# A change to a kernel

A Trainium2 kernel in raw Bass. Each change is traced through the code before it is run; then its result is given, and at the end why.

## The inputs

From the reference program:

~~~python
D_MODEL = 1024
BATCH = 1
SEQ = 256
DEPTH = 1
HEAD_DIM = 64
N_HEADS_MOBA = 8
N_HEADS_FOX = 8
MOBA_WIDTH = N_HEADS_MOBA * HEAD_DIM
FOX_WIDTH = N_HEADS_FOX * HEAD_DIM
MIX_WIDTH = MOBA_WIDTH + FOX_WIDTH
IN_WIDTH = 3 * MOBA_WIDTH + 3 * FOX_WIDTH + N_HEADS_FOX
MOBA_BLOCK = 256
MOBA_TOPK = 3
MOBA_QCHUNK = 64
FOX_QBLOCK = 128
N_BUCKETS = 32
MAX_DISTANCE = 128
N_MEM = 256
XATTN_HEADS = 4
XATTN_HEAD_DIM = D_MODEL // XATTN_HEADS
PEER_HEADS = 8
PEER_NKEYS = 128
PEER_N_EXPERTS = PEER_NKEYS * PEER_NKEYS
PEER_TOPK = 16
PEER_DKEY = 128
PEER_TOKEN_CHUNK = 128
EPS = 1e-6
NEG_INF = -1e30
kernel_name = "hymba_moba_fox_peer_layer"
_drawn_inputs = setup_inputs
def setup_inputs(seed: int = 0) -> dict:
    key = jax.random.key(seed)
    ks = jax.random.split(key, 24)
    nrm = lambda k, shape, s: jax.random.normal(k, shape, jnp.float32) * s
    gain = lambda k, shape: 1.0 + 0.01 * jax.random.normal(k, shape, jnp.float32)
    L = DEPTH
    return {
        "x": nrm(ks[0], (BATCH, SEQ, D_MODEL), 1.0),
        "mem": nrm(ks[1], (BATCH, N_MEM, D_MODEL), 1.0),
        "norm_mix": gain(ks[2], (L, D_MODEL)),
        "w_in": nrm(ks[3], (L, D_MODEL, IN_WIDTH), D_MODEL ** -0.5),
        "b_forget": 2.0 + 0.1 * jax.random.normal(ks[4], (L, N_HEADS_FOX), jnp.float32),
        "rel_bias": nrm(ks[5], (N_BUCKETS, N_HEADS_MOBA), 0.5),
        "g_moba_out": gain(ks[6], (L, MOBA_WIDTH)),
        "g_fox_out": gain(ks[7], (L, FOX_WIDTH)),
        "w_out": nrm(ks[8], (L, MIX_WIDTH, D_MODEL), MIX_WIDTH ** -0.5),
        "norm_xattn": gain(ks[9], (L, D_MODEL)),
        "norm_mem": gain(ks[10], (L, D_MODEL)),
        "w_xq": nrm(ks[11], (L, D_MODEL, D_MODEL), D_MODEL ** -0.5),
        "w_xk": nrm(ks[12], (L, D_MODEL, D_MODEL), D_MODEL ** -0.5),
        "w_xv": nrm(ks[13], (L, D_MODEL, D_MODEL), D_MODEL ** -0.5),
        "w_xo": nrm(ks[14], (L, D_MODEL, D_MODEL), D_MODEL ** -0.5),
        "norm_ffn": gain(ks[15], (L, D_MODEL)),
        "w_peer_query": nrm(ks[16], (L, D_MODEL, PEER_HEADS * PEER_DKEY), D_MODEL ** -0.5),
        "peer_subkeys_1": nrm(ks[17], (L, PEER_HEADS, PEER_NKEYS, PEER_DKEY // 2), (PEER_DKEY // 2) ** -0.5),
        "peer_subkeys_2": nrm(ks[18], (L, PEER_HEADS, PEER_NKEYS, PEER_DKEY // 2), (PEER_DKEY // 2) ** -0.5),
        "peer_expert_down": nrm(ks[19], (L, PEER_N_EXPERTS, D_MODEL), D_MODEL ** -0.5),
        "peer_expert_up": nrm(ks[20], (L, PEER_N_EXPERTS, D_MODEL), PEER_HEADS ** -0.5),
        "norm_final": gain(ks[21], (D_MODEL,)),
    }
def setup_inputs(seed=0):
    import zlib
    import numpy as np
    out = dict(_drawn_inputs(seed))
    spreads = {}
    factors = {'norm_mix': 3.129,
     'g_moba_out': 5.164,
     'g_fox_out': 5.415,
     'norm_xattn': 8.0,
     'norm_mem': 8.0,
     'norm_ffn': 35.944,
     'norm_final': 30.019}
    for name, (base, spread) in spreads.items():
        noise = np.random.default_rng([zlib.crc32(name.encode()), seed]).standard_normal(out[name].shape)
        drawn = base * np.exp(spread * noise) if base else spread * noise
        out[name] = __import__('jax').numpy.asarray(drawn.astype(out[name].dtype))
    for name, factor in factors.items():
        out[name] = (out[name] * factor).astype(out[name].dtype)
    return out
~~~

## The kernel

This version passes the check below. Parts that the changes do not touch are left out, as marked.

~~~python
import math
from contextlib import ExitStack
import numpy as np
import concourse.bass as bass
from concourse import mybir
P = 128
D = 1024
SEQ = 256
T = SEQ // P
M = 256
KC = D // P
HD = 64
NH = 8
BLK = 512
XH_N, XHD = 4, 256
PH, PK = 8, 16
NKEY = 128
N_BUCKETS, MAX_DISTANCE = 32, 128
EPS = 1e-6
NEG = -1e30
W_SLOTS = 6
MEM_SLOT = 5
HC = BLK // 2
NS = 12
DMA_SCRATCH = 4096
NB = 2
SIDE_END = 149
RINGS = ((0, 7), (49, 8), (81, 10), (101, 12), (SIDE_END, 8))
RING = RINGS[-1][1]
FIRST_LOOPED, LOOPED = 11, 4
LAG = 4
SPT = PH * PK
FDIST = 384
GAINS = 40
XH_W = 2 * T * D + GAINS
# ... lines 36 to 49 left out
def hybrid_layer(nc, A, out, bias_scratch):
    f32, i32, u32, f32r = mybir.dt.float32, mybir.dt.int32, mybir.dt.uint32, mybir.dt.float32r
    ALU, ACT, AX = mybir.AluOpType, mybir.ActivationFunctionType, mybir.AxisListType
# ... lines 53 to 57 left out
    SLOT = dict(zip(blocks, (0, 1, 2, 3, 4, 0, 1, 2, 3, 4, 0, 1, 2, 3, 4, MEM_SLOT)))
    NTH = {key: [k for k in blocks if SLOT[k] == SLOT[key]].index(key) + 1 for key in blocks}
    BEFORE = {key: [k for k in blocks if SLOT[k] == SLOT[key]][NTH[key] - 2] for key in blocks if NTH[key] > 1}
    halves = [(name, b, i) for name, b in blocks[:10] for i in range(2)]
    HN = {key: q for q, key in enumerate(halves)}
    def half_job(q):
        name, b, i = halves[q]
        return {"w_xk": ("mK", b, i), "w_xv": ("mV", b, i), "w_in": ("wina" if b in (2, 5) else "winv", b, i)}[name]
    def HN_of(st):
        return HN[({"mK": "w_xk", "mV": "w_xv"}[st[0]], st[1], st[2])]
    def quarters(name, t, i):
        return [(name, t, i, part) for part in range(4)]
    def high(q):
        return [("high", q, 0)] if q < len(halves) else []
    def low(q):
        return [("low", q, 0)] if q < len(halves) else []
    def pair(name, t, p):
        return [(name, t, 2 * p), (name, t, 2 * p + 1)] if p < NH else []
    def whole_pair(t, p, between=()):
        return pair("PT", t, p) + pair("S", t, p + 1) + list(between) + pair("O", t, p)
    W_HALVES = 12
    main = [("first", 0, j) for j in range(4)] + [("second", 0, j) for j in range(2)] + [half_job(0)]
# ... lines 80 to 85 left out
    beside = {3: [("bias", 0, 0), ("f_parts", 0, 0)], 4: [("forget", 0, 0)], 5: [("root_m", 0, 0), ("root_m", 0, 1)],
              6: [("turn", 1, 0), ("fexp", 0, 0)], 7: [("spread", 1, 0)], 8: [("fsum", 0, 0)],
              9: [("m_parts", 0, 0)], 10: [("m_parts", 0, 1)]}
    for q in range(3, W_HALVES):
        ahead = q + 2 if q < W_HALVES - 1 else len(halves)
        main += high(ahead) + [half_job(q)] + low(ahead) + beside.get(q, [])
    fill = sum([quarters(*half_job(q)) for q in range(W_HALVES, len(halves) - 1)], [])
    main += pair("S", 0, 0) + high(W_HALVES + 1)
    late = low(W_HALVES + 1)
    for p in range(NH):
        now = fill[:4 - p % 2]
        fill = fill[len(now):]
        main += now[:2] + pair("PT", 0, p) + pair("S", 0, p + 1)
# ... lines 99 to 102 left out
        main += late + now[2:3] + pair("O", 0, p) + now[3:]
        late = []
        for st in now[2:]:
            if st[3] == 3:
                main += high(HN_of(st) + 2)
                late += low(HN_of(st) + 2)
        main += {4: [("o_out", 0, 0), ("o_root", 0, 0), ("o_scale", 0, 0)],
                 6: [("oT", 0, 0)]}.get(p, [])
    main += late + [("o_out", 0, 1), ("o_root", 0, 1)]
    wout, xq = [quarters("wout", 0, b) for b in range(2)], [quarters("xq", 0, b) for b in range(2)]
    last = quarters(*half_job(len(halves) - 1))
    main += wout[0][:2] + pair("S", 1, 0) + wout[1][:2] + [("o_scale", 0, 1), ("oT", 0, 1)]
    main += whole_pair(1, 0, wout[0][2:3]) + wout[0][3:] + whole_pair(1, 1, wout[1][2:3]) + wout[1][3:]
    main += last[:1] + [("xT", 0, 0)] + last[1:2] + [("xT", 0, 1), ("root_x", 0, 0)]
    main += xq[0][:1] + whole_pair(1, 2, xq[0][1:2]) + [("rstd_x", 0, 0)]
    main += last[2:] + whole_pair(1, 3, xq[0][2:3]) + xq[0][3:]
    main += xq[1][:1] + [("xS", 0, 0)] + xq[1][1:2] + [("xS", 0, 1), ("xnorm", 0, 0)]
    main += xq[1][2:3] + whole_pair(1, 4, [("xPT", 0, 0), ("xnorm", 0, 1)] + xq[1][3:]) + [("xPT", 0, 1), ("xO", 0, 0)]
    main += whole_pair(1, 5, [("xS", 0, 2)]) + [("xO", 0, 1), ("xnorm", 0, 2)]
# ... lines 122 to 141 left out
    HURRIED = (("wq_next", 0, 0), ("sc_next", 0, 0), ("sc_next", 0, 1), ("wq", 0, 0), ("sc", 0, 0), ("sc", 0, 1))
    OWN = ("root_x", "rstd_x", "xnorm", "square_p", "root_p", "rstd_p")
    def after_slot(n, products):
        own = []
        for i, (at, st) in enumerate(slots):
            if products and isinstance(at, tuple):
                own += [(i, st + (part,)) for part, when in enumerate(at) if when == n]
            elif products:
                own += [(i, st + (None,))] if at == n else []
            else:
                last = at[-1] if isinstance(at, tuple) else at
                own += [(i, st)] if (last if st[0] in OWN else last + (1 if st in HURRIED else LAG)) == n else []
        own.sort(key=lambda e: (e[1][0] in ("xPT",), e[0]))
        return [st for _, st in own]
    def buffer(n):
        since, size = [r for r in RINGS if r[0] <= n][-1]
        return (n - since) % size
    def diag_of(n):
        return (n - SIDE_END) % RING if n >= SIDE_END else (n - SIDE_END) % NS
    LOOP_AT = (FIRST_LOOPED - 1) * PK - 10
    LOOP_END = LOOP_AT + LOOPED * PK
    def dot_of(n):
        return LOOP_AT + (n - LOOP_AT) % PK if LOOP_AT <= n < LOOP_END else n
    def users(n):
        return [m for m in range(n) if buffer(m) == buffer(n)]
    FREED_BY = {3: ("wout", 1, 1), 5: ("wout", 1, 0), 7: ("xq", 1, 1), 9: ("xO", 1, XH_N - 1), 11: ("xo", 1, 1)}
    def block_heads(name, t, b):
        if name.endswith("_first"):
            return range(1)
        if name.endswith("_next"):
            return range(1, 2)
        return range(2 if t == 0 and b == 0 else 4 * b, 4 * b + 4)
    TOP = ("keys", "key places", "keys out", "more keys", "more key places", "candidates", "sums", "sum places",
# ... lines 175 to 177 left out
        for j, part in enumerate(TOP):
# ... lines 179 to 185 left out
    def whole(steps, part):
        return [st[:3] for st in steps if len(st) == 3 or st[3] in (None, part)]
# ... lines 188 to 196 left out
    MN = {key: n for n, key in enumerate(m_jobs)}
    VN = {key: n for n, key in enumerate(v_jobs)}
    AN = {key: n for n, key in enumerate(a_jobs)}
    ctx = ExitStack()
    with ctx:
        def sb(name, shape, dt=f32):
            return ctx.enter_context(nc.sbuf_tensor(name, shape, dt))
        def pb(name, shape, dt=f32):
            return ctx.enter_context(nc.psum_tensor(name, shape, dt))
        def sem(name):
            return ctx.enter_context(nc.semaphore(name))
        first = ExitStack()
        with first:
            W_r, SPARE_r, QKVB_r, XH_r, SG_r, diag_r = [
                first.enter_context(nc.sbuf_tensor(name + "_r", shape, f32r))
                for name, shape in (("weights", [P, W_SLOTS, KC * BLK]), ("spare", [P, 4, D]), ("qkvb", [P, 8, D]),
                                    ("x_and_h", [P, XH_W]), ("scaled_gffn", [P, 2, D]), ("diag", [P, NS, P]))]
        W = sb("weights", [P, W_SLOTS, KC * BLK])
        SPARE = sb("spare", [P, 4, D])
        QKVB = sb("qkvb", [P, 8, D])
        XH = sb("x_and_h", [P, XH_W])
        SG = sb("scaled_gffn", [P, 2, D])
        diag = sb("diag", [P, NS, P])
        Q, K = [QKVB[:, 2 * i:2 * i + 2, :].rearrange("p a (c t x) -> p (a c) t x", t=T, x=P) for i in range(2)]
        V = QKVB[:, 4:6, :]
        B = QKVB[:, 6:8, :].rearrange("p a (h x) -> p (a h) x", h=4)
        gcol = XH[:, 2 * D:2 * D + GAINS]
        X = [XH[:, 0:D], XH[:, 3 * D + GAINS:XH_W]]
        HTpage = [XH[:, D:2 * D], XH[:, 2 * D + GAINS:3 * D + GAINS]]
        HT = [h.rearrange("p (c x) -> p c x", c=KC) for h in HTpage]
        KM = sb("mem_k", [P, KC, M])
        VM = sb("mem_v", [P, 2, D])
        XS = SG[:, 0, :]
        XQ = XS[:, :].rearrange("p (c x) -> p c x", c=KC)
        gffn = SG[:, 1, :]
        ident = sb("ident", [P, P])
        FM = sb("fox_mask", [P, SEQ])
        Ssb = sb("s_sb", [P, 2, SEQ])
        spare_row = sb("spare_row", [P, 2 * D])
        both = spare_row[:, 0:D].rearrange("p (a x) -> p a x", a=4)
        Pr, PT = both[:, 0:2, :], both[:, 2:4, :]
        XPr = sb("x_probs", [P, 2, M])
        XPT = sb("x_probs_t", [P, 2, M])
        skT = sb("subkeys_t", [P, PH, NKEY])
        wf = sb("w_forget", [P, KC, NH])
# ... lines 242 to 269 left out
        IDX = sb("expert_idx", [P, 3, PK], i32)
        GATE = sb("gates", [P, 3, PK])
# ... lines 272 to 282 left out
        ROWS = [QKVB[:, 2 * i:2 * i + 2, :].rearrange("p a x -> p (a x)") for i in range(NB)]
# ... lines 284 to 286 left out
        w_query = [of.rearrange("p a x -> p (a x)").rearrange("p (k c) -> p k c", k=KC)
                   for of in (SPARE[:, :, :], QKVB[:, 4:8, :])]
        def wslot(name, b):
            return SLOT[(name, b)]
        def wblk(name, b):
            return W[:, wslot(name, b), :].rearrange("p (k c) -> p k c", k=KC)
        SALL = [XH[:, 0:2 * D], W[:, wslot("w_xq", 1), 0:2 * D]]
        head_scores = FM[:, :]
        QR = [XS[:, :].rearrange("p (h x) -> p h x", h=PH),
              W[:, wslot("w_xq", 0), 0:D].rearrange("p (h x) -> p h x", h=PH)]
        gfin = sb("gfin", [P, D])[:, :]
        spread_of = [XPr[:, w, :] for w in range(2)]
        ones, turned = XPT[:, 0, 0:P], XPT[:, 1, :].rearrange("p (t x) -> p t x", t=T)
        brow = Pr[0:NH, :, :].rearrange("p a x -> p (a x)")[:, 0:FDIST]
        onehot = Ssb[0:N_BUCKETS + 1, :, :].rearrange("p a x -> p (a x)")[:, 0:FDIST]
        YS = X
        WH_r = [SPARE_r[:, 2 * i:2 * i + 2, :].rearrange("p a x -> p (a x)").rearrange("p (k c) -> p k c", k=KC)
# ... lines 304 to 310 left out
        M_cols, ML_r = [of[:, 1, :].rearrange("p (k x) -> p k x", k=KC) for of in (MEMS, MEMS_r)]
        def half_block(q, of):
            wname, b, half = halves[q]
            return of[:, wslot(wname, b), :].rearrange("p (h k c) -> p h k c", h=2, k=KC)[:, half, :, :]
# ... lines 315 to 320 left out
        YP = [y, v_pair]
        HP = [hp, a_pair]
        v_full, v_free = sem("v_full"), sem("v_free")
# ... lines 324 to 329 left out
        ld_sk, ld_rel, ld_wf, ld_gffn, ld_gfin = (sem("ld_sk"), sem("ld_rel"), sem("ld_wf"), sem("ld_gffn"),
                                                  sem("ld_gfin"))
# ... lines 332 to 334 left out
        w_full = [sem(f"w_full{i}") for i in range(W_SLOTS)]
# ... lines 336 to 339 left out
        xs_done = sem("xs_done")
        brow_out, ld_bias = sem("brow_out"), sem("ld_bias")
        table_touched, touch_ready = sem("table_touched"), sem("touch_ready")
        sums_zero = sem("sums_zero")
        fz, fe, fe1, fl, nc_ready = sem("fz"), sem("fe"), sem("fe1"), sem("fl"), sem("nc_ready")
        high_ready, low_ready = sem("high_ready"), sem("low_ready")
        mh_ready, ml_ready, hh_ready, hl_ready = sem("mh_ready"), sem("ml_ready"), sem("hh_ready"), sem("hl_ready")
        p_ready, o_full = sem("p_ready"), sem("o_full")
        o_raw = sem("o_raw")
        xmax, xp = sem("xmax"), sem("xp")
        top_in, top_exp, idx_ready, gate_ready = sem("top_in"), sem("top_e"), sem("idx_ready"), sem("gate_ready")
        row_in = [sem(f"row_in{i}") for i in range(max(size for _, size in RINGS))]
        scores_in, idx_staged, idx_copied, inverse_in = (sem("scores_in"), sem("idx_staged"), sem("idx_copied"),
# ... lines 353 to 361 left out
        def bank_of(key):
            if key in MN:
                return mb[MN[key] % 2]
            return vb[VN[key] % 2] if key in VN else ab[AN[key] % 2]
        def full(key):
            if key in MN:
                return m_full, MN[key] + 1
            return (v_full, VN[key] + 1) if key in VN else (a_full, AN[key] + 1)
        def freed(key):
            if key in MN:
                by_vector = key[0] in ("wout", "mK")
                return (m_added if by_vector else m_free,
                        len([k for k in m_jobs[:MN[key] + 1] if (k[0] in ("wout", "mK")) == by_vector]))
            return (v_free, VN[key] + 1) if key in VN else (a_free, AN[key] + 1)
        roots = [st for st in ordered if st[0] in ("root_m", "root_h", "o_root", "root_x", "root_p")]
        roots += [("root_y", 0, 0)]
        BY_STEPS = [st for st in roots if st[1] == 1 and st[0] in ("root_x", "root_p")] + [("root_y", 0, 0)]
        SUMS = {key: n + 1 for n, key in enumerate(roots)}
        SQ = {key: n + 1 for n, key in enumerate(st for st in roots if st not in BY_STEPS)}
        scales = [st for st in whole(main, 3) + [st for _, st in slots]
                  if st[0] in ("scale_m", "scale_h", "o_scale")]
        XN = {key: n + 1 for n, key in enumerate(scales)}
        SN = {key[1:]: n for n, key in enumerate(st for st in main if st[0] == "S")}
        def col(name, t, i):
            return {"root_m": i, "root_h": 2 + t, "o_root": 4 + 2 * t + i, "root_x": 8 + 2 * t,
                    "root_p": 9 + 2 * t, "root_y": 12}[name]
# ... lines 388 to 390 left out
        LAST = T * SPT - 1
# ... lines 392 to 394 left out
        def rms(name, t):
            return stat[:, col(name, t, 0):col(name, t, 0) + 1]
        MEM = [MEMS[:, 0, m * D:(m + 1) * D] for m in range(2)]
        block = ctx.enter_context(nc.Block())
        @block.sync
        def _(sp):
            def used_up(name, b):
                if name == "w_out":
                    return full(("wout", 1, b))
                return full(half_job(HN[(name, b, 1)]))
            def load_block(name, b):
                key = (name, b)
                if key in BEFORE:
                    sp.wait_ge(*used_up(*BEFORE[key]))
                sp.dma_start(W[:, SLOT[key], :], A[name][b]).then_inc(w_full[SLOT[key]], 16)
            slot, some = SLOT[("w_in", 0)], KC // 2 * HC
            pieces = (XH[:, 2 * D:2 * D + GAINS + 2 * SEQ], HTpage[1][:, 2 * SEQ:4 * SEQ], HTpage[0])
# ... lines 412 to 421 left out
            sp.dma_start(W[:, slot, 2 * some:4 * some], A["w_in"][blocks[1][1]][:, 2 * some:4 * some])\
                .then_inc(w_full[slot], 16)
            load_block(*blocks[2])
            sp.wait_ge(rel_one, 1)
# ... lines 426 to 440 left out
                sp.dma_start(B[:, h, :], toeplitz).then_inc(ld_bias, 16)
            for name, b in (("w_xk", 1), ("w_xv", 0), ("w_xv", 1)):
                load_block(name, b)
            sp.dma_start(skT[:, :, :], A["subkeys_cols"]).then_inc(ld_sk, 16)
            load_block("w_out", 0)
            load_block("w_out", 1)
            sp.wait_ge(*full(("wina", 5, 1)))
            sp.dma_start(gffn[:, :], A["norm_ffn"][0:1, :].broadcast_to([P, D])).then_inc(ld_gffn, 16)
            load_block("w_xq", 0)
            load_block("w_xq", 1)
            sp.wait_ge(*full(("mV", 1, 1)))
            load_block("w_xo", 0)
            load_block("w_xo", 1)
            for b in range(2):
                if b == 1:
                    sp.wait_ge(o_full, 2 * T)
                sp.dma_start(w_query[b].rearrange("p k c -> p (k c)"), A["w_peer_query"][b]).then_inc(ld_query[b], 16)
# ... lines 458 to 467 left out
        def _(pool):
            def link(ins, n):
                ins.then_inc(pool_ch, 1)
                pool.wait_ge(pool_ch, n)
# ... lines 472 to 478 left out
            pool.affine_select(out=FM[:], in_=FM[:], compare_op=ALU.is_ge, fill=NEG, base=P,
                               pattern=[[-1, SEQ]], channel_multiplier=1).then_inc(fm_ready, 1)
            pool.memset(diag_r[:, 0:6, :].bitcast(f32), 0.0).then_inc(sums_zero, 1)
            pool.iota(iota16[:], [[1, PK]], base=0, channel_multiplier=0,
                      allow_small_or_imprecise_dtypes=True).then_inc(io_ready, 1)
# ... lines 484 to 488 left out
            for n in range(T * SPT):
# ... lines 490 to 500 left out
                elif buffer(n) in FREED_BY:
                    pool.wait_ge(*full(FREED_BY[buffer(n)]))
                if n < LAST - 1:
                    pool.indirect_dma_start(ROWS[buffer(n)], None, expert_rows,
# ... lines 505 to 515 left out
        def _(act):
# ... lines 517 to 519 left out
            def square(key, src, junk):
                norm_n[0] += 1
                n = col(*key)
                nc.scalar.activation(junk, src, ACT.Square, scale=D ** -0.5 if key in BY_STEPS else 1.0,
                                     accum_out=stat[:, n:n + 1]).then_inc(sum_done, 1)
            def root(key, src, junk, width):
                square(key, src, junk)
                root_of_sum(key, width)
            def root_of_sum(key, width):
                n = col(*key)
                if key in BY_STEPS:
                    return
                act.wait_ge(sum_done, norm_n[0])
                nc.scalar.activation(stat[:, n:n + 1], stat[:, n:n + 1], ACT.Sqrt, bias=eps[:, 0:1],
                                     scale=1.0 / width).then_inc(sq_done, 1)
            def job(key):
                act.wait_ge(*full(key))
                return bank_of(key)
            def step(name, t, i):
# ... lines 539 to 547 left out
                elif name == "bias":
                    src = job(key)
                    act.copy(brow, src[0:NH, 0:FDIST]).then_inc(a_free, 1)
                    act.wait_ge(a_free, AN[key] + 1)
                    act.dma_start(bias_scratch, brow.unsqueeze(1).broadcast_to([NH, P, FDIST])).then_inc(brow_out, 16)
                elif name == "mV":
                    src = job(key)
# ... lines 555 to 559 left out
                elif name == "m_parts":
                    act.wait_ge(ld_mem_cols, 16)
                    for k in range(4 * i, 4 * i + 4):
                        act.mul(MH_r[:, k, :], M_cols[:, k, :], gcol[:, 24 + k:25 + k]).then_inc(mh_ready, 1)
                elif name == "first":
                    own = slice(2 * i, 2 * i + 2)
                    act.wait_ge(ld_cols[min(i, 2)], 16)
                    for k in range(2 * i, 2 * i + 2):
                        act.mul(HH_r[:, k, :], H_cols[k], gcol[:, k:k + 1]).then_inc(hh_ready, 1)
                    act.wait_ge(w_first[min(i, 2)], 16)
                    act.copy(WH_r[0][:, own, :], half_block(0, W)[:, own, :]).then_inc(first_high, 1)
                elif name == "second":
                    own = slice(4 * i, 4 * i + 4)
                    act.wait_ge(w_full[SLOT[blocks[0]]] if i else w_tail, 16)
                    act.copy(WH_r[1][:, own, :], half_block(1, W)[:, own, :]).then_inc(first_high, 1)
                elif name == "spread":
                    src = job(key)
                    act.copy(spread_of[t], src[:, 0:SEQ]).then_inc(m_free, 1)
                elif name == "high":
                    wname, b, half = halves[t]
                    if t == 2:
                        act.wait_ge(w_second, 16)
                    else:
                        act.wait_ge(w_full[SLOT[(wname, b)]], 16 * NTH[(wname, b)])
                    act.wait_ge(*full(half_job(t - 2)))
                    act.copy(WH_r[t % 2], half_block(t, W)).then_inc(high_ready, 1)
                elif name == "sqrt_table":
                    nc.scalar.activation(stat[:, 15:16], eps[:, 0:1], ACT.Sqrt)
                elif name == "f_parts":
                    act.wait_ge(ld_wf, 32)
                    act.copy(wfh[:, :, :], wf[:, :, :]).then_inc(hh_ready, 1)
                elif name == "fexp":
                    act.wait_ge(fz, 1)
# ... lines 593 to 603 left out
                elif name == "S":
                    n, nk = SN[(t, i)], (t + 1) * P
                    act.wait_ge(v_free, VN[key] + 1)
                    if n >= 2:
                        prev = [k for k, v in SN.items() if v == n - 2][0]
                        act.wait_ge(a_full, AN[("PT",) + prev] + 1)
                    nc.scalar.activation(Pr[:, n % 2, 0:nk], Ssb[:, n % 2, 0:nk], ACT.Exp,
                                         bias=nmx[:, n % 2:n % 2 + 1], scale=-1.0,
                                         accum_out=rsum[:, t, i:i + 1]).then_inc(p_ready, 1)
                elif name == "PT":
                    src, n, nk = job(key), SN[(t, i)], (t + 1) * P
                    act.copy(PT[:, n % 2, 0:nk], src[:, 0:nk]).then_inc(a_free, 1)
                elif name == "o_root":
                    act.wait_ge(o_raw, 2 * t + i + 1)
                    junk = QKVB[:, 1, :] if t else XS
                    root(key, HTpage[t][:, i * BLK:(i + 1) * BLK], junk[:, i * BLK:(i + 1) * BLK], BLK)
                elif name == "root_x":
                    act.wait_ge(*freed(("wout", t, 0)))
                    act.wait_ge(*freed(("wout", t, 1)))
                    root(key, X[t], HTpage[t] if t else XS[:, :], D)
                elif name == "xq":
                    src = job(key)
                    act.mul(XQ[:, 4 * i:4 * i + 4, :], src[:, :].rearrange("p (c x) -> p c x", c=4),
                            XHD ** -0.5).then_inc(freed(key)[0], 1)
                elif name == "xS":
                    n = t * XH_N + i
# ... lines 630 to 664 left out
            def top_softmax(H):
                act.wait_ge(top_in, H + 1)
                nc.scalar.activation(texp[:], tv[:], ACT.Exp, bias=tneg[:, 0:1], scale=rms("root_p", H // PH),
                                     accum_out=tsum[:, 0:1])\
                    .then_inc(top_exp, 1)
# ... lines 670 to 683 left out
            def looped_head(n):
                for H in range(FIRST_LOOPED, FIRST_LOOPED + LOOPED):
                    at = (H - 1) * PK - 10
                    if n == at - 3:
                        act.wait_ge(*freed(("sc", 1, 2 * ((H - PH) // 4) + 1)))
                        act.copy(head_scores, SALL[1][:, (H - PH) * 2 * NKEY:(H - PH + 1) * 2 * NKEY])\
                            .then_inc(scores_in, 1)
                    if n == at + PK + 1:
                        act.wait_ge(inverse_in, H - FIRST_LOOPED + 1)
                        nc.scalar.activation(GATE[:, H % 3, :], texp[:, :], ACT.Copy, scale=tinv[:, 0:1])\
                            .then_inc(gate_ready, 1)
# ... lines 695 to 721 left out
        def _(dve):
            chain = [0]
            def link(ins):
                ins.then_inc(dve_ch, 1)
                chain[0] += 1
                dve.wait_ge(dve_ch, chain[0])
            def job(key):
                dve.wait_ge(*full(key))
                return bank_of(key)
            def rstd(key):
                c = col(*key)
                if key in BY_STEPS:
                    return rsqrt_by_steps(key, stat[:, c:c + 1])
                dve.wait_ge(sq_done, SQ[key])
                link(nc.vector.reciprocal(stat[:, c:c + 1], stat[:, c:c + 1]))
                return stat[:, c:c + 1]
# ... lines 738 to 752 left out
            def gained(key, half, dst, c0):
                src = job(key)
                gain = gcol[:, c0 + 4 * half:c0 + 4 * half + 4].unsqueeze(2).broadcast_to([P, 4, P])
                nc.vector.tensor_tensor(dst[:, 4 * half:4 * half + 4, :],
                                        src[:, :].rearrange("p (c x) -> p c x", c=4),
                                        gain, ALU.mult).then_inc(freed(key)[0], 1)
            def step(name, t, i):
# ... lines 760 to 832 left out
                elif name == "projected" or name == "winv" and HN[("w_in", t, i)] > 1:
                    src, b = job(("winv", t, i)), t
                    dve.wait_ge(*freed(("spread", 0, 0)))
                    lo = (b // 3) * 4 + 2 * i
                    dst = (Q if b % 3 == 0 else K)[:, lo:lo + 2, :, :]
                    nc.vector.scalar_tensor_tensor(
                        out=dst.rearrange("p c t x -> p c (t x)"), in0=src[:, :].rearrange("p (c x) -> p c x", c=2),
                        scalar=HD ** -0.5 if b % 3 == 0 else 1.0,
                        in1=spread_of[0].unsqueeze(1).broadcast_to([P, 2, SEQ]),
                        op0=ALU.mult, op1=ALU.mult).then_inc(v_free, 1)
                elif name == "mK":
                    src = job(key)
                    dve.wait_ge(*freed(("spread", 1, 0)))
                    nc.vector.tensor_tensor(KM[:, 4 * t + 2 * i:4 * t + 2 * i + 2, :],
                                            src[:, :].rearrange("p (c x) -> p c x", c=2),
                                            spread_of[1].unsqueeze(1).broadcast_to([P, 2, M]), ALU.mult)\
                        .then_inc(freed(key)[0], 1)
                elif name == "S":
                    n, nk = SN[(t, i)], (t + 1) * P
# ... lines 852 to 858 left out
                    nc.vector.tensor_tensor_reduce(out=Ssb[:, n % 2, 0:nk], in0=src[:, 0:nk], in1=add,
                                                   scale=-1.0, scalar=3e38, op0=ALU.add, op1=ALU.min,
                                                   accum_out=nmx[:, n % 2:n % 2 + 1]).then_inc(v_free, 1)
                elif name == "o_out":
                    own = slice(i * NH, (i + 1) * NH)
# ... lines 864 to 869 left out
                        rinv[:, t, own].unsqueeze(2).broadcast_to([P, NH, HD]),
                        ALU.mult).then_inc(o_raw, 1)
                elif name == "o_scale":
                    r = rstd(("o_root", t, i))
                    part = HTpage[t][:, i * BLK:(i + 1) * BLK]
                    nc.vector.tensor_scalar(part, part, r, None, ALU.mult).then_inc(xs_done, 1)
                elif name == "oT":
                    gained(key, i, HT[t], 8)
                elif name in ("wout", "xo"):
                    src = job(key)
                    part = X[t][:, i * BLK:(i + 1) * BLK]
                    nc.vector.tensor_tensor(part, src[:, :], part, ALU.add).then_inc(freed(key)[0], 1)
                elif name == "rstd_x":
                    rstd(("root_x", t, 0))
# ... lines 884 to 898 left out
                elif name == "xO":
                    src = job(key)
                    nc.vector.tensor_copy(XQ[:, 2 * i:2 * i + 2, :],
                                          src[:, 0:2 * P].rearrange("p (c x) -> p c x", c=2)).then_inc(v_free, 1)
                elif name == "pT":
                    gained(key, i, HT[t], 32)
            def start_dots():
                dve.wait_ge(*freed(("xq", 0, 1)))
                dve.wait_ge(ld_gffn, 16)
                nc.vector.tensor_tensor(HP[0][:, :], X[0], gffn[:, :], ALU.mult).then_inc(hp_ready, 1)
            top_n = [0]
            def t_mark(ins):
                ins.then_inc(top_ch, 1)
                top_n[0] += 1
                return top_n[0]
            def after(k):
                dve.wait_ge(top_ch, k)
# ... lines 916 to 919 left out
                def experts(ks, nk, nb, skip=0):
                    own = slice(ks.start + skip, ks.stop)
                    after(t_mark(nc.vector.tensor_tensor(
                        hot[:, :, ks, 0:nb], pabf[:, :, ks].unsqueeze(3).broadcast_to([P, 2, nk, nb]),
                        iota16[:, 0:nb].unsqueeze(1).unsqueeze(1).broadcast_to([P, 2, nk, nb]), ALU.is_equal)))
                    after(t_mark(nc.vector.tensor_tensor(
                        hot[:, :, ks, 0:nb], hot[:, :, ks, 0:nb],
                        kf[:, :, 0:nb].unsqueeze(2).broadcast_to([P, 2, nk, nb]), ALU.mult)))
                    after(t_mark(nc.vector.tensor_reduce(picked[:, :, ks], hot[:, :, ks, 0:nb], AX.X, ALU.add)))
                    nc.vector.scalar_tensor_tensor(out=IDX[:, 0, own], in0=picked[:, 0, own], scalar=float(NKEY),
                                                   in1=picked[:, 1, own], op0=ALU.mult, op1=ALU.add)\
                        .then_inc(idx_ready, 1)
# ... lines 932 to 1072 left out
            def static_scores(H):
                return SALL[H // PH][:, (H % PH) * 2 * NKEY:(H % PH + 1) * 2 * NKEY]
            def dot(n, turn=None):
                rows, at = ROWS[buffer(n)][:, 0:D], 16 * (len(users(n)) + 1)
                dve.wait_ge(row_in[buffer(n)], at if turn is None else turn * (16 * PK // RING) + at)
                nc.vector.tensor_tensor_reduce(out=rows, in0=HP[n // SPT][:, :], in1=rows,
                                               scale=1.0, scalar=0.0, op0=ALU.mult, op1=ALU.add,
                                               accum_out=dots[:, dot_of(n):dot_of(n) + 1]).then_inc(dot_done, 1)
            def start_second():
                dve.wait_ge(a_free, len(a_jobs))
                nc.vector.tensor_tensor(HP[1][:, :], X[1], gffn[:, :], ALU.mult).then_inc(hp_ready, 1)
            def finish_first():
                r = rstd(("root_y", 0, 0))
                dve.wait_ge(ld_gfin, 16)
                nc.vector.scalar_tensor_tensor(out=YS[0], in0=YP[0][:, :], scalar=r, in1=gfin,
                                               op0=ALU.mult, op1=ALU.mult).then_inc(out_ready, 1)
# ... lines 1089 to 1146 left out
        def _(pe):
            def bank_for(key):
                before = MN if key in MN else VN if key in VN else AN
                jobs = m_jobs if key in MN else v_jobs if key in VN else a_jobs
                if before[key] >= 2:
                    pe.wait_ge(*freed(jobs[before[key] - 2]))
                return bank_of(key)
            def weights(name, b):
                pe.wait_ge(w_full[SLOT[(name, b)]], 16 * NTH[(name, b)])
                return wblk(name, b)
            def transposes(key, rows, half):
                bank = bank_for(key)
                for c in range(4):
                    k = 4 * half + c
                    ins = nc.tensor.transpose(bank[:, c * P:(c + 1) * P], rows[:, k * P:(k + 1) * P], ident[:, :])
                ins.then_inc(full(key)[0], 1)
            def product(bank, lo, n, lhs, rhs, chunks=KC, some=None):
                for k in some or range(chunks):
                    ins = nc.tensor.matmul(bank[:, lo:lo + n], lhs(k), rhs(k), start=(k == 0), stop=(k == chunks - 1))
                return ins
            def split_product(bank, lo, n, a_high, a_low, b_high, b_low, some=range(KC), begins=True, ends=True):
                for k in some:
                    for p, (a, b) in enumerate(((a_high, b_high), (a_high, b_low), (a_low, b_high))):
                        ins = nc.tensor.matmul(bank[:, lo:lo + n], a(k), b(k),
                                               start=(begins and k == 0 and p == 0),
                                               stop=(ends and k == KC - 1 and p == 2))
                return ins
            def h_high(k):
                return HH_r[:, k, :]
            def h_low(k):
                return HL_r[k]
            def mem_high(k):
                return MH_r[:, k, :]
            def mem_low(k):
                return ML_r[:, k, :]
# ... lines 1182 to 1198 left out
            def first_product(bank):
                w_low, w_high = half_block(0, W_r), WH_r[0]
                for j in range(4):
                    pe.wait_ge(hl_ready, 2 * j + 2)
                    pe.wait_ge(first_low, j + 1)
                    for c in range(2):
                        own = slice(c * P, (c + 1) * P)
                        ins = split_product(bank, c * SEQ, SEQ, lambda k: w_high[:, k, own],
                                            lambda k: w_low[:, k, own], h_high, h_low, range(2 * j, 2 * j + 2),
                                            c == 0, c == 1)
                return ins
            def quarter(part):
                return range(4) if part is None else range(part, part + 1)
            def step(name, t, i, part=None):
# ... lines 1213 to 1239 left out
                elif name in ("winv", "wina"):
# ... lines 1241 to 1247 left out
                    if ends:
                        ins.then_inc(full(key)[0], 1)
                elif name == "S":
                    if SN[(t, i)] == 0:
                        pe.wait_ge(a_free, AN[("wina", 5, 1)] + 1)
                        pe.wait_ge(v_free, VN[("winv", 4, 1)] + 1)
                        pe.wait_ge(nc_ready, 1)
                    nk = (t + 1) * P
# ... lines 1256 to 1278 left out
                elif name == "O":
                    n = SN[(t, i)]
                    pe.wait_ge(a_free, AN[("PT", t, i)] + 1)
                    if t and i % NH == 0:
                        pe.wait_ge(o_raw, 2 * (t - 1) + i // NH + 1)
# ... lines 1284 to 1288 left out
                elif name == "oT":
                    pe.wait_ge(xs_done, XN[("o_scale", t, i)])
                    transposes(key, HTpage[t], i)
                elif name == "wout":
                    w, bank = wblk("w_out", i), bank_of(key)
                    if begins:
                        weights("w_out", i)
                        bank_for(key)
                    for c in quarter(part):
                        if c in (0, 2):
                            pe.wait_ge(*freed(("oT", t, c // 2)))
                        ins = product(bank, 0, BLK, lambda k: HT[t][:, k, :], lambda k: w[:, k, :],
                                      some=range(2 * c, 2 * c + 2))
                    if ends:
                        ins.then_inc(full(key)[0], 1)
                elif name == "xT":
                    pe.wait_ge(*freed(("wout", t, i)))
                    transposes(key, X[t], i)
                elif name == "xq":
                    w, bank = wblk("w_xq", i), bank_of(key)
                    if begins:
                        weights("w_xq", i)
                        pe.wait_ge(v_free, VN[("xT", t, 1)] + 1)
                        bank_for(key)
                    for c in quarter(part):
                        ins = product(bank, c * P, P, lambda k: w[:, k, c * P:(c + 1) * P], lambda k: HT[t][:, k, :])
                    if ends:
                        ins.then_inc(full(key)[0], 1)
                elif name == "xS":
                    pe.wait_ge(*freed(("xq", t, i // 2)))
                    pe.wait_ge(*freed(("mK", i // 2, i % 2)))
                    bank = bank_for(key)
                    product(bank, 0, M, lambda j: XQ[:, 2 * i + j, :], lambda j: KM[:, 2 * i + j, :], 2)\
# ... lines 1322 to 1330 left out
                elif name == "xO":
                    pe.wait_ge(a_free, AN[("xPT", t, i)] + 1)
                    pe.wait_ge(*freed(("mV", i // 2, i % 2)))
                    bank = bank_for(key)
                    for c in range(2):
# ... lines 1336 to 1339 left out
                elif name == "xo":
                    w, bank = wblk("w_xo", i), vb[VN[key] % 2]
                    if begins:
                        weights("w_xo", i)
                        pe.wait_ge(v_free, VN[("xO", t, XH_N - 1)] + 1)
                        bank_for(key)
                    for c in quarter(part):
# ... lines 1347 to 1392 left out
            def y_start(t, b):
                nc.tensor.matmul(YP[t][:, b * BLK:(b + 1) * BLK], ident[:, :], X[t][:, b * BLK:(b + 1) * BLK],
                                 start=True, stop=False)
            def up(n, i, r, t, last):
                pe.wait_ge(diag_done, n + 1)
                for b in range(2):
                    ins = nc.tensor.matmul(YP[t][:, b * BLK:(b + 1) * BLK], diag[:, i, :],
                                           ROWS[r][:, D + b * BLK:D + (b + 1) * BLK], start=False, stop=last)
                ins.then_inc(up_used, 1)
            def flat_up(n):
                up(n, diag_of(n), buffer(n), n // SPT, n % SPT == SPT - 1)
            def warm(products):
                for _ in range(products):
                    nc.tensor.matmul(y[:, 0:P], ident[:, :], ident[:, :], start=True, stop=True)
# ... lines 1407 to 1432 left out
INPUTS = ["x", "mem", "norm_mix", "w_in", "b_forget", "rel_bias", "g_moba_out", "g_fox_out", "w_out", "norm_xattn",
          "norm_mem", "w_xq", "w_xk", "w_xv", "w_xo", "norm_ffn", "w_peer_query", "peer_subkeys_1",
          "peer_subkeys_2", "peer_expert_down", "peer_expert_up", "norm_final"]
def kernel(**inputs):
# ... lines 1437 to 1444 left out
    def columns(a):
        return np.ascontiguousarray(a.T.reshape(KC, P, -1).transpose(1, 0, 2))
    def weight_blocks(w, halves):
        k, c = w.shape[0] // P, BLK // halves
        parts = w.reshape(k, P, w.shape[1] // BLK, halves, c).transpose(2, 1, 3, 0, 4)
        return np.ascontiguousarray(parts.reshape(w.shape[1] // BLK, P, k * BLK))
# ... lines 1451 to 1465 left out
    for key, a in arrays.items():
        aps[key[3:]] = nc.dram_tensor(key, a.shape, mybir.dt.from_np(a.dtype), kind="ExternalInput").ap()
    out = nc.dram_tensor("out", (1, SEQ, D), mybir.dt.float32, kind="ExternalOutput").ap()
    bias_scratch = nc.dram_tensor("bias_scratch", (NH, P, FDIST), mybir.dt.float32).ap()
# ... lines 1470 to 1473 left out
~~~

## The check

Each version is built for the chip and then run in the instruction-level simulator with its race detector on. The run must end, and the outputs must be finite and agree with the reference within bounds. A version can fail by a data race, a semaphore race, a deadlock, NaN or inf, wrong values, a read of memory that it has not written, or a refusal by the build. The simulator fills memory that was never written with NaN and refuses most reads of bytes that still belong to an earlier tile.

## Change 1, to the kernel above

~~~diff
--- before.py
+++ after.py
@@ -89,6 +89,9 @@
     for q in range(3, W_HALVES):
         ahead = q + 2 if q < W_HALVES - 1 else len(halves)
         main += high(ahead) + [half_job(q)] + low(ahead) + beside.get(q, [])
+    out_parts = [(b, 2 * half + c) for half in range(2) for b in range(2) for c in range(2)]
+    def out_split(n):
+        return [("out_high", n, 0), ("out_low", n, 0)]
     fill = sum([quarters(*half_job(q)) for q in range(W_HALVES, len(halves) - 1)], [])
     main += pair("S", 0, 0) + high(W_HALVES + 1)
     late = low(W_HALVES + 1)
@@ -106,13 +109,14 @@
             if st[3] == 3:
                 main += high(HN_of(st) + 2)
                 late += low(HN_of(st) + 2)
-        main += {4: [("o_out", 0, 0), ("o_root", 0, 0), ("o_scale", 0, 0)],
-                 6: [("oT", 0, 0)]}.get(p, [])
+        main += {4: [("o_out", 0, 0), ("o_root", 0, 0), ("o_scale", 0, 0)] + out_split(0), 5: out_split(1),
+                 6: [("oT", 0, 0)] + out_split(2), 7: out_split(3)}.get(p, [])
     main += late + [("o_out", 0, 1), ("o_root", 0, 1)]
     wout, xq = [quarters("wout", 0, b) for b in range(2)], [quarters("xq", 0, b) for b in range(2)]
     last = quarters(*half_job(len(halves) - 1))
-    main += wout[0][:2] + pair("S", 1, 0) + wout[1][:2] + [("o_scale", 0, 1), ("oT", 0, 1)]
-    main += whole_pair(1, 0, wout[0][2:3]) + wout[0][3:] + whole_pair(1, 1, wout[1][2:3]) + wout[1][3:]
+    main += wout[0][:2] + pair("S", 1, 0) + [("o_scale", 0, 1)] + out_split(4) + wout[1][:2] + [("oT", 0, 1)] + out_split(5)
+    main += pair("PT", 1, 0) + pair("S", 1, 1) + out_split(6) + wout[0][2:3] + pair("O", 1, 0) + wout[0][3:] + out_split(7)
+    main += whole_pair(1, 1, wout[1][2:3]) + wout[1][3:]
     main += last[:1] + [("xT", 0, 0)] + last[1:2] + [("xT", 0, 1), ("root_x", 0, 0)]
     main += xq[0][:1] + whole_pair(1, 2, xq[0][1:2]) + [("rstd_x", 0, 0)]
     main += last[2:] + whole_pair(1, 3, xq[0][2:3]) + xq[0][3:]
@@ -207,16 +211,18 @@
             return ctx.enter_context(nc.semaphore(name))
         first = ExitStack()
         with first:
-            W_r, SPARE_r, QKVB_r, XH_r, SG_r, diag_r = [
+            W_r, SPARE_r, QKVB_r, XH_r, SG_r, diag_r, spare_row_r, gfin_r = [
                 first.enter_context(nc.sbuf_tensor(name + "_r", shape, f32r))
                 for name, shape in (("weights", [P, W_SLOTS, KC * BLK]), ("spare", [P, 4, D]), ("qkvb", [P, 8, D]),
-                                    ("x_and_h", [P, XH_W]), ("scaled_gffn", [P, 2, D]), ("diag", [P, NS, P]))]
+                                    ("x_and_h", [P, XH_W]), ("scaled_gffn", [P, 2, D]), ("diag", [P, NS, P]),
+                                    ("spare_row", [P, 2 * D]), ("gfin", [P, D]))]
         W = sb("weights", [P, W_SLOTS, KC * BLK])
         SPARE = sb("spare", [P, 4, D])
         QKVB = sb("qkvb", [P, 8, D])
         XH = sb("x_and_h", [P, XH_W])
         SG = sb("scaled_gffn", [P, 2, D])
         diag = sb("diag", [P, NS, P])
+        spare_row, gfin = sb("spare_row", [P, 2 * D]), sb("gfin", [P, D])[:, :]
         Q, K = [QKVB[:, 2 * i:2 * i + 2, :].rearrange("p a (c t x) -> p (a c) t x", t=T, x=P) for i in range(2)]
         V = QKVB[:, 4:6, :]
         B = QKVB[:, 6:8, :].rearrange("p a (h x) -> p (a h) x", h=4)
@@ -232,7 +238,6 @@
         ident = sb("ident", [P, P])
         FM = sb("fox_mask", [P, SEQ])
         Ssb = sb("s_sb", [P, 2, SEQ])
-        spare_row = sb("spare_row", [P, 2 * D])
         both = spare_row[:, 0:D].rearrange("p (a x) -> p a x", a=4)
         Pr, PT = both[:, 0:2, :], both[:, 2:4, :]
         XPr = sb("x_probs", [P, 2, M])
@@ -294,7 +299,12 @@
         head_scores = FM[:, :]
         QR = [XS[:, :].rearrange("p (h x) -> p h x", h=PH),
               W[:, wslot("w_xq", 0), 0:D].rearrange("p (h x) -> p h x", h=PH)]
-        gfin = sb("gfin", [P, D])[:, :]
+        OH_r, OL_r = [of.rearrange("p (k x) -> p k x", k=KC) for of in (XH_r[:, D:2 * D], SG_r[:, 0, :])]
+        out_pages = [of.rearrange("p (k c) -> p k c", k=2) for of in
+                     (spare_row_r[:, D:2 * D], gfin_r[:, :], SG_r[:, 1, :], XH_r[:, 2 * D + GAINS:3 * D + GAINS])]
+        def out_block(n, of):
+            b, c = out_parts[n]
+            return of[:, wslot("w_out", b), :].rearrange("p (k c) -> p k c", k=KC)[:, 2 * c:2 * c + 2, :]
         spread_of = [XPr[:, w, :] for w in range(2)]
         ones, turned = XPT[:, 0, 0:P], XPT[:, 1, :].rearrange("p (t x) -> p t x", t=T)
         brow = Pr[0:NH, :, :].rearrange("p a x -> p (a x)")[:, 0:FDIST]
@@ -343,6 +353,7 @@
         sums_zero = sem("sums_zero")
         fz, fe, fe1, fl, nc_ready = sem("fz"), sem("fe"), sem("fe1"), sem("fl"), sem("nc_ready")
         high_ready, low_ready = sem("high_ready"), sem("low_ready")
+        out_high, out_low, out_used, oh_ready = sem("out_high"), sem("out_low"), sem("out_used"), sem("oh_ready")
         mh_ready, ml_ready, hh_ready, hl_ready = sem("mh_ready"), sem("ml_ready"), sem("hh_ready"), sem("hl_ready")
         p_ready, o_full = sem("p_ready"), sem("o_full")
         o_raw = sem("o_raw")
@@ -444,10 +455,12 @@
             sp.dma_start(skT[:, :, :], A["subkeys_cols"]).then_inc(ld_sk, 16)
             load_block("w_out", 0)
             load_block("w_out", 1)
-            sp.wait_ge(*full(("wina", 5, 1)))
-            sp.dma_start(gffn[:, :], A["norm_ffn"][0:1, :].broadcast_to([P, D])).then_inc(ld_gffn, 16)
             load_block("w_xq", 0)
             load_block("w_xq", 1)
+            for b in range(2):
+                sp.wait_ge(*full(("wout", 0, b)))
+                sp.dma_start(W[:, SLOT[("w_out", b)], :], A["w_out"][b]).then_inc(w_full[SLOT[("w_out", b)]], 16)
+            sp.dma_start(gffn[:, :], A["norm_ffn"][0:1, :].broadcast_to([P, D])).then_inc(ld_gffn, 16)
             sp.wait_ge(*full(("mV", 1, 1)))
             load_block("w_xo", 0)
             load_block("w_xo", 1)
@@ -583,6 +596,19 @@
                         act.wait_ge(w_full[SLOT[(wname, b)]], 16 * NTH[(wname, b)])
                     act.wait_ge(*full(half_job(t - 2)))
                     act.copy(WH_r[t % 2], half_block(t, W)).then_inc(high_ready, 1)
+                elif name == "out_high":
+                    b = out_parts[t][0]
+                    act.wait_ge(w_full[SLOT[("w_out", b)]], 16 * NTH[("w_out", b)])
+                    if t >= 4:
+                        act.wait_ge(out_used, t - 3)
+                    elif t >= 2:
+                        act.wait_ge(*full(("wina", 5, 1)))
+                    act.copy(out_pages[t % 4], out_block(t, W)).then_inc(out_high, 1)
+                elif name == "oT" and t == 0:
+                    src = job(key)
+                    for c in range(4):
+                        k = 4 * i + c
+                        act.mul(OH_r[:, k, :], src[:, c * P:(c + 1) * P], gcol[:, 8 + k:9 + k]).then_inc(oh_ready, 1)
                 elif name == "sqrt_table":
                     nc.scalar.activation(stat[:, 15:16], eps[:, 0:1], ACT.Sqrt)
                 elif name == "f_parts":
@@ -873,6 +899,19 @@
                     r = rstd(("o_root", t, i))
                     part = HTpage[t][:, i * BLK:(i + 1) * BLK]
                     nc.vector.tensor_scalar(part, part, r, None, ALU.mult).then_inc(xs_done, 1)
+                elif name == "out_low":
+                    dve.wait_ge(out_high, t + 1)
+                    nc.vector.tensor_tensor(out_block(t, W_r), out_block(t, W), out_pages[t % 4].bitcast(f32),
+                                            ALU.subtract).then_inc(out_low, 1)
+                elif name == "oT" and t == 0:
+                    src = job(key)
+                    for c in range(4):
+                        k = 4 * i + c
+                        dve.wait_ge(oh_ready, k + 1)
+                        ins = nc.vector.scalar_tensor_tensor(out=OL_r[:, k, :], in0=src[:, c * P:(c + 1) * P],
+                                                             scalar=gcol[:, 8 + k:9 + k], in1=OH_r[:, k, :].bitcast(f32),
+                                                             op0=ALU.mult, op1=ALU.subtract)
+                    ins.then_inc(v_free, 1)
                 elif name == "oT":
                     gained(key, i, HT[t], 8)
                 elif name in ("wout", "xo"):
@@ -1292,9 +1331,21 @@
                 elif name == "wout":
                     w, bank = wblk("w_out", i), bank_of(key)
                     if begins:
-                        weights("w_out", i)
+                        if t:
+                            pe.wait_ge(w_full[SLOT[("w_out", i)]], 16 * (NTH[("w_out", i)] + 1))
                         bank_for(key)
-                    for c in quarter(part):
+                    if t == 0:
+                        n = out_parts.index((i, part))
+                        w_low, w_high = out_block(n, W_r), out_pages[n % 4]
+                        if part % 2 == 0:
+                            pe.wait_ge(*freed(("oT", t, part // 2)))
+                        pe.wait_ge(out_low, n + 1)
+                        ins = split_product(bank, 0, BLK, lambda k: OH_r[:, k, :], lambda k: OL_r[:, k, :],
+                                            lambda k: w_high[:, k % 2, :], lambda k: w_low[:, k % 2, :],
+                                            range(2 * part, 2 * part + 2))
+                        if part < 2:
+                            ins.then_inc(out_used, 1)
+                    for c in quarter(part) if t else []:
                         if c in (0, 2):
                             pe.wait_ge(*freed(("oT", t, c // 2)))
                         ins = product(bank, 0, BLK, lambda k: HT[t][:, k, :], lambda k: w[:, k, :],
~~~

### Trace

1. Hunks in order.
 - Schedule: `out_parts` and `out_split(n)` are added; eight high/low steps are placed in `main`, and `wout`, `oT` and pairs 0 and 1 of t=1 are respaced.
 - Tensors: f32r twins `spare_row_r` and `gfin_r`; `spare_row` and `gfin` are allocated earlier.
 - Views: `OH_r` (HTpage[0]), `OL_r` (SG page 0), four `out_pages`, and `out_block`.
 - Semaphores: `out_high`, `out_low`, `out_used`, `oh_ready`.
 - Sync: w_out is loaded a second time after each `wout(0,b)`; the gffn load moves behind that and loses its `wina` wait.
 - ACT: `out_high` and a t=0 `oT`. DVE: `out_low` and a t=0 `oT`.
 - PE: `wout` at t=0 becomes a three-term split product; t=1 waits for the reload.

2. Aliasing. The f32r stack allocates weights, spare, qkvb, x_and_h, scaled_gffn, diag, spare_row, gfin, then closes. The f32 tensors follow in the same order and shapes, ending with `spare_row, gfin = sb("spare_row", [P, 2 * D]), sb("gfin", [P, D])[:, :]`. Each twin covers the same bytes. The old `sb` calls for both are gone or replaced, so no space is added.

3. Part numbering. The comprehension gives n=0..7 as (0,0),(0,1),(1,0),(1,1),(0,2),(0,3),(1,2),(1,3). PE issues wout0 parts 0,1, wout1 parts 0,1, wout0 part 2, part 3, wout1 part 2, part 3. That is n=0..7 in order. `out_block` takes chunks 2c and 2c+1, PE multiplies `range(2 * part, 2 * part + 2)`, and `k % 2` picks the page half. For n=7, chunks 6 and 7 match halves 0 and 1. Each page is 1024 columns, or 2 by 512. The indices agree.

4. Does accumulation start and stop once? `start` needs k==0 and p==0, so only the first matmul of part 0 has it; `stop` comes at k==7, p==2. Banks of `wout(0,0)` and `wout(0,1)` are the two `mb` banks by consecutive MN, so the interleaved groups do not clear each other. `for c in quarter(part) if t else []` is empty at t=0, leaving `ins` as the last split matmul; parts 0 and 1 increment `out_used`, part 3 increments full.

5. Could the page waits deadlock? n=4 waits `out_used` ≥ 1, n=5 ≥ 2, n=6 ≥ 3, n=7 ≥ 4. The matching PE quarters are n=0,1,2,3. n=0 needs `freed(("oT",0,0))` and `out_low` ≥ 1, both placed at p=4 and p=6 of t=0. Step `out_split(4)` stands after `wout[0][:2]`, and `out_split(5)` after `wout[1][:2]`. Quarters n=2,3 need `out_low` 3 and 4, from p=6 and p=7. n=4 needs oT(0,1), placed before it; `out_split(6)` and `(7)` precede quarters 6 and 7. Every awaited step is earlier in the shared order, so no cycle forms here.

6. Is w_out present for `out_high(0)` at p=4 and `out_high(2)` at p=6? Slot 0 held blocks 0, 5, 10, so NTH is 3 and the wait is 48. Its load waits for block 5, a w_in block finished before the fill. Slot 1 waits for block 6, whose last half is q=13; the fill consumes 4,3,4 quarters, so its eighth quarter falls in p=2. Both loads can arrive.

7. Reload. `sp.wait_ge(*full(("wout", 0, b)))` follows the last PE read of slot b; PE had waited `out_low`, and DVE had waited `out_high`, so all three readers or writers of the slot are done. The reload raises the count from 48 to 64, and t=1 waits `16 * (NTH + 1)` = 64. All waits for 48 precede PE's last quarter, so no wait can be met by the wrong increment. The w_xq loads stand before these waits and w_xo after them; w_xo is wanted only later, so Sync does not block an input that wout(0) needs.

8. gffn load. Page 2 is `SG_r[:, 1, :]`, read by n=2 and n=6. The load follows full of wout(0,0) and wout(0,1), and the second covers n=7, hence n=6. The dropped `wina` wait is implied: `out_high(2)` waits it and precedes those. `start_dots` still waits `ld_gffn` 16.

9. Earlier users of the pages. n=2 waits `full(("wina", 5, 1))`, and n=3 follows it on ACT, so operands kept in SG page 1 and HTpage[1] for the w_in products are done. Pages 0 and 1 have no wait at n=0,1. `both` stops at column D of spare_row, and page 0 begins at D. The printed use of gfin is `finish_first`, but its load is in left-out lines, as are expert-row aliases of spare_row. Those cannot be settled here; the gathers need the indices, made after wout.

10. Later users of page 3. `o_out(1,0)` writes HTpage[1] after O jobs of t=1 that PE issues behind n=7. The Trainium skill (TensorE page) says MATMULs complete in program order, so O's full covers the read.

11. OL against the norm scratch. `o_root(0,0)` uses XS[:, 0:512] as junk, and `o_root(0,1)` uses 512:1024. `oT(0,0)` writes OL 0:512, disjoint from the second. Each half of OL is written after `o_scale`, which waits `sq_done`, so junk and OL are ordered. `root_x(0)` overwrites all of XS only after both wout frees, after PE read OL.

12. OH against transposes. ACT waits the full of oT(0,i), and transposes read exactly columns 512i to 512i+511 of HTpage[0], the bytes OH half i replaces. The other half is untouched.

13. Bank release and visibility. DVE waits `oh_ready` k+1 before each subtraction, values 1..4 then 5..8. Only the fourth increments `v_free`. ACT's four reads and writes are covered through `oh_ready`; DVE's earlier three writes precede the last on a queue that the TensorE page calls strict FIFO. PE waits that `v_free` by `freed(("oT", t, part // 2))`.

14. Do two engines meet on one PSUM bank? After ACT finishes chunk 0, DVE reads chunk 0 while ACT may read chunk 1 of the same bank. The Trainium skill (PSUM page) says ScalarE-read with VectorE-read on one bank and quadrant raises a collision on silicon, even at disjoint columns. The check is a simulator with a race detector; both accesses are reads of ordered data. Whether read-read pairs are reported is not shown, so this remains a real risk.

15. Operand legality. ACT writes f32r from W or PSUM; DVE takes one PSUM input, one SBUF f32 bitcast and a [P,1] pointer; matmul operands are all f32r. These forms fit the stated engine access. Values: high plus low rebuilds the operand, leaving only the low-low product out, which is tiny.

16. Weighing. Page reuse, semaphore counts, the reload and aliasing close. The open items are the unseen gfin load and the ACT/DVE joint read in step 14, which would appear as B. The riskiest new write is the page overwrite at n=4..7, closed by `act.wait_ge(out_used, t - 3)`. The forecast is a pass, with B as the leading alternative.

Verdict before the run: it passes the check (chance of passing: 76 in 100).

### Result

The version failed with a data race.

~~~text
PsumBankConflict: PSUM bank conflict (core 0): DVE READ(v_bank) and the earlier Activation READ(v_bank) both use PSUM bank 1, partitions 0-31, and nothing orders them: the earlier instruction is Activation instruction #106 and engine DVE is only synchronized with Activation instructions through #103.
Prior Instruction I-1427 : ACT Activation out=[dt.float32r@x_and_h_r_set+1408:[[4136, 128], [1, 128]]] in=[dt.float32@v_bank_set+896:[[1024, 128], [1, 128]], 0, dt.float32@x_and_h_set+2059:[[4136, 128], [1, 1]], 0] func=ActivationFunctionType.Identity  update:S[oh_ready]++1
Current Instruction I-3486 : DVE TensorScalarPtr wait:S[oh_ready]>=1 out=[dt.float32r@scaled_gffn_r_set:[[2048, 128], [1, 128]]] in=[dt.float32@v_bank_set+512:[[1024, 128], [1, 128]], dt.float32@x_and_h_set+2056:[[4136, 128], [1, 1]], dt.float32@x_and_h_r_set+1024:[[4136, 128], [1, 128]]] op0=AluOpType.mult reverse0=False op1=AluOpType.subtract reverse1=False apply_transpose=False is_tensor_scalar_addr=False is_scalar_tensor_tensor=True is_tensor_tensor_scan=False negate_second_output=False 
~~~

## Trying a fix

Step 14 found this fault. Activation #106 reads `v_bank` at +896, chunk 3 of `oT(0,0)`, while DVE at +512 waits only `oh_ready` ≥ 1, hence #103. DVE's first read needs the count of the half's fourth ACT read: `4 * i + 4`.

~~~diff
--- before.py
+++ after.py
@@ -906,7 +906,7 @@
                 elif name == "oT" and t == 0:
                     src = job(key)
+                    dve.wait_ge(oh_ready, 4 * i + 4)
                     for c in range(4):
                         k = 4 * i + c
-                        dve.wait_ge(oh_ready, k + 1)
                         ins = nc.vector.scalar_tensor_tensor(out=OL_r[:, k, :], in0=src[:, c * P:(c + 1) * P],
                                                              scalar=gcol[:, 8 + k:9 + k], in1=OH_r[:, k, :].bitcast(f32),
~~~

DVE now starts reading the bank after all four ACT reads of that half: count 4 for `oT(0,0)`, 8 for `oT(0,1)`. ACT waits nothing of DVE inside `oT`, so no cycle is added, and `v_free` still follows both readers. What remains is a fault hidden behind the first: the gfin load in left-out lines, or the reuse of pages and of `OL_r`. The run passed the first two page copies before stopping, which favours a pass. Chance of passing: 82 in 100.

The patched version passed the check.

The pass confirms that four counts per half order both engines' reads of the bank, and that no second fault showed in the check; the patched version was not run on a chip. The patch cures the fault. It gives up the overlap of DVE's subtractions with ACT's multiplies inside one half and keeps the split product. The forecast's doubt about the gfin load concerned left-out lines.

## Why change 1 failed

The rule goes by bank and 32-partition quadrant: two engines may not access one at the same time, reads against reads and disjoint columns included. It comes from the Trainium skill's PSUM page, which measured mostly wrong data for colliding readers; on a chip the values read could be wrong when the reads overlap (not run). Before the change DVE alone read this bank for `oT`, through `gained`, so no second reader existed.

The trace in hindsight. Step 14 described the right pair and cited the right page, then discounted it: "Whether read-read pairs are reported is not shown". The check as printed lists "a data race" without naming bank conflicts, and the result shows that the simulator reports this read-read pair under that class. Step 14 also said "both accesses are reads of ordered data": both reads come after the transposes, but they are not ordered against each other, and the bank rule asks for the latter.

The printed code settled it. With k=0, `dve.wait_ge(oh_ready, k + 1)` leaves three of the half's four ACT reads unordered against DVE's first, and no line makes those reads wait for DVE. The program therefore permits the overlap, whatever the timing of one run. Step 16 nevertheless ranked it second behind a pass.

Step 13 called ACT's four reads "covered through `oh_ready`". That holds for handing the bank back to PE, since DVE's last wait needs all four of that half. It does not keep DVE's earlier reads apart from ACT's. The patched version asks for that last count before the first read.

To carry over. When a change lets two engines access one PSUM bank in the same 32-partition quadrant, through one tile or several, check that each access of one engine is ordered against each access of the other, in either direction, reads against reads included; a per-chunk semaphore that orders only the data is not enough.
